# Scratch tile placement in the Newton refinement of the reciprocal square root used by the closing RMS norm

A Trainium2 kernel in Tile, reviewed for correctness before it was run.

## The reference

~~~python
import jax, jax.numpy as jnp
from jax import lax
import numpy as np
D_MODEL = 1024
BATCH = 1
SEQ = 512
DEPTH = 1
DEC_BATCH = 8
DEC_SEQ = 1
PAST_LEN = 4096
PAGE_SIZE = 128
RET_DK = 256
RET_HEADS = D_MODEL // 256
RET_DV = 2 * RET_DK
RET_QK = RET_HEADS * RET_DK
RET_V = RET_HEADS * RET_DV
RET_CHUNK = 128
ROPE_BASE = 10000.0
GM_GROUPS = 4
GM_WIDTH = D_MODEL
GM_CG = GM_WIDTH // GM_GROUPS
GM_CHUNK = 128
D_FF = ((8 * D_MODEL // 3 + 255) // 256) * 256
EPS = 1e-6
D_IN = 2 * RET_QK + 2 * RET_V + 2 * GM_WIDTH + 2 * D_MODEL
SPLIT_IDX = (
    RET_QK,
    2 * RET_QK,
    2 * RET_QK + RET_V,
    2 * RET_QK + 2 * RET_V,
    2 * RET_QK + 2 * RET_V + GM_WIDTH,
    2 * RET_QK + 2 * RET_V + 2 * GM_WIDTH,
    2 * RET_QK + 2 * RET_V + 2 * GM_WIDTH + D_MODEL,
)
kernel_name = "retention_gmlp_hybrid_step"
def rms_norm(x, g):
    xf = x.astype(jnp.float32)
    y = xf * lax.rsqrt(jnp.mean(xf * xf, axis=-1, keepdims=True) + EPS)
    return (y * g.astype(jnp.float32)).astype(x.dtype)
def head_rms(x):
    xf = x.astype(jnp.float32)
    return xf * lax.rsqrt(jnp.mean(xf * xf, axis=-1, keepdims=True) + EPS)
def layer_norm(x, g, b):
    xf = x.astype(jnp.float32)
    mu = jnp.mean(xf, axis=-1, keepdims=True)
    xc = xf - mu
    y = xc * lax.rsqrt(jnp.mean(xc * xc, axis=-1, keepdims=True) + EPS)
    return (y * g.astype(jnp.float32) + b.astype(jnp.float32)).astype(x.dtype)
def rotary(x, pos):
    half = x.shape[-1] // 2
    inv = ROPE_BASE ** (-jnp.arange(half, dtype=jnp.float32) / half)
    ang = pos[:, None] * inv[None, :]
    cos = jnp.cos(ang)[None, :, None, :]
    sin = jnp.sin(ang)[None, :, None, :]
    x1 = x[..., :half].astype(jnp.float32)
    x2 = x[..., half:].astype(jnp.float32)
    return jnp.concatenate([x1 * cos - x2 * sin, x1 * sin + x2 * cos], axis=-1)
def retention(q, k, v, state0):
    B, T, H, DK = q.shape
    DV = v.shape[-1]
    L = min(T, RET_CHUNK)
    nc = T // L
    lg = jnp.log1p(-jnp.exp2(-5.0 - jnp.arange(H, dtype=jnp.float32)))
    n = jnp.arange(L, dtype=jnp.float32)
    diff = n[:, None] - n[None, :]
    intra_decay = jnp.where(diff[None] >= 0,
                            jnp.exp(jnp.maximum(diff, 0.0)[None] * lg[:, None, None]), 0.0)
    q_decay = jnp.exp((n + 1.0)[:, None] * lg[None, :])[None, :, :, None]
    k_decay = jnp.exp((L - 1.0 - n)[:, None] * lg[None, :])[None, :, :, None]
    chunk_decay = jnp.exp(L * lg)[None, :, None, None]
    def to_chunks(a):
        return a.reshape(B, nc, L, H, a.shape[-1]).transpose(1, 0, 2, 3, 4)
    def step(state, qkv):
        qc, kc, vc = qkv
        scores = jnp.einsum('bthd,bshd->bhts', qc, kc) * intra_decay[None]
        o = (jnp.einsum('bhts,bshv->bthv', scores, vc)
             + jnp.einsum('bthd,bhdv->bthv', qc, state) * q_decay)
        new_state = chunk_decay * state + jnp.einsum('bthd,bthv->bhdv', kc * k_decay, vc)
        return new_state, o
    state, o = lax.scan(step, state0, (to_chunks(q), to_chunks(k), to_chunks(v)))
    o = o.transpose(1, 0, 2, 3, 4).reshape(B, T, H, DV)
    return o, state
def chunk_gmlp(u, v, gm_ws, gm_bs):
    B, T, _ = v.shape
    L = min(T, GM_CHUNK)
    nc = T // L
    vc = v.reshape(B, nc, L, GM_GROUPS, GM_CG)
    ws = jnp.tril(gm_ws[:, :L, :L])
    bias = gm_bs[:, :L].T[None, None, :, :, None]
    mixed = jnp.einsum('gts,bnsgc->bntgc', ws, vc) + bias
    return u * mixed.reshape(B, T, GM_WIDTH)
def hybrid_layer(x, ret_state0, pos, norm_mix_g, w_in, w_ret_o, gm_ln_g, gm_ln_b,
                 gm_ws, gm_bs, w_gm_o, w_o, norm_ffn_g, w_ffn_in, w_ffn_down):
    B, T, _ = x.shape
    xn = rms_norm(x, norm_mix_g)
    z = xn @ w_in
    q, k, v, g, gu, gv, a_ret, a_gm = jnp.split(z, SPLIT_IDX, axis=-1)
    q = rotary(q.reshape(B, T, RET_HEADS, RET_DK), pos)
    k = rotary(k.reshape(B, T, RET_HEADS, RET_DK), pos) * (RET_DK ** -0.5)
    v = v.reshape(B, T, RET_HEADS, RET_DV).astype(jnp.float32)
    o, new_state = retention(q, k, v, ret_state0.astype(jnp.float32))
    o = head_rms(o).reshape(B, T, RET_V)
    branch_ret = (jax.nn.silu(g.astype(jnp.float32)) * o).astype(x.dtype) @ w_ret_o
    gu = jax.nn.gelu(gu)
    gv = layer_norm(jax.nn.gelu(gv), gm_ln_g, gm_ln_b)
    branch_gm = chunk_gmlp(gu, gv, gm_ws, gm_bs) @ w_gm_o
    m = jax.nn.sigmoid(a_ret) * branch_ret + jax.nn.sigmoid(a_gm) * branch_gm
    h = x + (m @ w_o).astype(x.dtype)
    hn = rms_norm(h, norm_ffn_g)
    f_gate, f_up = jnp.split(hn @ w_ffn_in, 2, axis=-1)
    h = h + ((jax.nn.silu(f_gate) * f_up) @ w_ffn_down).astype(x.dtype)
    return h, new_state, gv
def setup_inputs(seed: int = 0) -> dict:
    key = jax.random.key(seed)
    ks = jax.random.split(key, 20)
    nrm = lambda k, shape, s: jax.random.normal(k, shape, jnp.float32) * s
    return {
        "x_prompt": nrm(ks[0], (BATCH, SEQ, D_MODEL), 1.0),
        "x_sample": nrm(ks[1], (DEC_BATCH, DEC_SEQ, D_MODEL), 1.0),
        "state_ret": nrm(ks[2], (DEPTH, DEC_BATCH, RET_HEADS, RET_DK, RET_DV), 0.5),
        "norm_mix_g": 1.0 + nrm(ks[3], (DEPTH, D_MODEL), 0.05),
        "w_in": nrm(ks[4], (DEPTH, D_MODEL, D_IN), D_MODEL ** -0.5),
        "w_ret_o": nrm(ks[5], (DEPTH, RET_V, D_MODEL), RET_V ** -0.5),
        "gm_ln_g": 1.0 + nrm(ks[6], (DEPTH, GM_WIDTH), 0.05),
        "gm_ln_b": nrm(ks[7], (DEPTH, GM_WIDTH), 0.02),
        "gm_ws": nrm(ks[8], (DEPTH, GM_GROUPS, GM_CHUNK, GM_CHUNK), GM_CHUNK ** -0.5),
        "gm_bs": 1.0 + nrm(ks[9], (DEPTH, GM_GROUPS, GM_CHUNK), 0.1),
        "w_gm_o": nrm(ks[10], (DEPTH, GM_WIDTH, D_MODEL), GM_WIDTH ** -0.5),
        "w_o": nrm(ks[11], (DEPTH, D_MODEL, D_MODEL), D_MODEL ** -0.5),
        "norm_ffn_g": 1.0 + nrm(ks[12], (DEPTH, D_MODEL), 0.05),
        "w_ffn_in": nrm(ks[13], (DEPTH, D_MODEL, 2 * D_FF), D_MODEL ** -0.5),
        "w_ffn_down": nrm(ks[14], (DEPTH, D_FF, D_MODEL), D_FF ** -0.5),
        "norm_final_g": 1.0 + nrm(ks[15], (D_MODEL,), 0.05),
    }
def reference(x_prompt, x_sample, state_ret, norm_mix_g, w_in, w_ret_o, gm_ln_g, gm_ln_b,
              gm_ws, gm_bs, w_gm_o, w_o, norm_ffn_g, w_ffn_in, w_ffn_down, norm_final_g):
    pos_prompt = jnp.arange(SEQ, dtype=jnp.float32)
    pos_sample = PAST_LEN + jnp.arange(DEC_SEQ, dtype=jnp.float32)
    hp, hs = x_prompt, x_sample
    ret_p, ret_s, gmv_s = [], [], []
    for l in range(DEPTH):
        w = (norm_mix_g[l], w_in[l], w_ret_o[l], gm_ln_g[l], gm_ln_b[l], gm_ws[l], gm_bs[l],
             w_gm_o[l], w_o[l], norm_ffn_g[l], w_ffn_in[l], w_ffn_down[l])
        zero_state = jnp.zeros((BATCH, RET_HEADS, RET_DK, RET_DV), jnp.float32)
        hp, sp, _ = hybrid_layer(hp, zero_state, pos_prompt, *w)
        hs, ss, vs = hybrid_layer(hs, state_ret[l], pos_sample, *w)
        ret_p.append(sp)
        ret_s.append(ss)
        gmv_s.append(vs)
    y_prompt = rms_norm(hp, norm_final_g)
    y_sample = rms_norm(hs, norm_final_g)
    ret_state_prompt = jnp.stack(ret_p)
    ret_state_sample = jnp.stack(ret_s)
    gm_v_sample = jnp.stack(gmv_s)
    return (y_prompt, y_sample, ret_state_prompt, ret_state_sample, gm_v_sample)
_drawn_inputs = setup_inputs
def setup_inputs(seed=0):
    import zlib
    import numpy as np
    out = dict(_drawn_inputs(seed))
    spreads = {}
    factors = {'gm_ln_b': 2.874}
    for name, (base, spread) in spreads.items():
        noise = np.random.default_rng([zlib.crc32(name.encode()), seed]).standard_normal(out[name].shape)
        drawn = base * np.exp(spread * noise) if base else spread * noise
        out[name] = __import__('jax').numpy.asarray(drawn.astype(out[name].dtype))
    for name, factor in factors.items():
        out[name] = (out[name] * factor).astype(out[name].dtype)
    return out
~~~

## The kernel before

This version deadlocked:

~~~text
DeadlockException: Deadlock detected!
Tile rr_t_13146 (needed by I-13147, InstTensorScalarPtr from kernel.py::111) is waiting for a slot of tag 'stat' of pool 'tmp' (bufs=4); all of that tag's slots are held by rr_v_13123, rr_v_13142, rr_y_13122, rr_y_13141.
If the tiles on a line above must be live at the same time, raise bufs= for their tag or give some of them another tag.
  line 855, in kernel: with tile.TileContext(nc, schedule_with_timeline_sim=True) as tc:
~~~

Parts that the change does not touch are left out, as marked.

~~~python
from contextlib import ExitStack, nullcontext
import concourse.bass as bass
import concourse.tile as tile
from concourse import mybir
from concourse._compat import with_exitstack
F32 = mybir.dt.float32
F32R = mybir.dt.float32r
I32 = mybir.dt.int32
AF = mybir.ActivationFunctionType
ALU = mybir.AluOpType
P = 128
D = 1024
KT = D // P
NP = 512
NS = 8
T = NP + NS
HT = T // 2
H = 4
DK = 256
DV = 512
NC = 4
G = 4
NF = 2816 // P
PAST = 4096
EPS = 1e-6
NBIG = 24
NACT = 10
NTMP = 5
NWARM = 16
def halves(ap):
    return ap.rearrange("p (a b) -> p a b", a=2)
@with_exitstack
def step_kernel(ctx: ExitStack, tc: tile.TileContext, io):
    nc = tc.nc
    const = ctx.enter_context(tc.tile_pool(name="const", bufs=1))
    wp = ctx.enter_context(tc.tile_pool(name="wp", bufs=2))
    wpools = {"wraw": [wp] * 3, "whi": [wp] * 2, "wlo": [wp] * 2}
    wturn = dict.fromkeys(wpools, 0)
    big = ctx.enter_context(tc.tile_pool(name="big", bufs=NBIG))
    tmp = ctx.enter_context(tc.tile_pool(name="tmp", bufs=NTMP))
    small = ctx.enter_context(tc.tile_pool(name="small", bufs=3))
    dram = ctx.enter_context(tc.tile_pool(name="dram", bufs=1, space=bass.MemoryType.DRAM))
    psm = ctx.enter_context(tc.tile_pool(name="psm", bufs=2, space=bass.MemoryType.PSUM))
    psa = ctx.enter_context(tc.tile_pool(name="psa", bufs=4, space=bass.MemoryType.PSUM))
    def ttile(name):
        return tmp.tile([P, T], F32, name=name, tag="tmp")
    def pair(name):
        return big.tile([P, 2, T], F32R, name=name, tag="big")
    def wide(name, dt=F32):
        return big.tile([P, 2, T], dt, name=name, tag="big")
    def flat(t):
        return t.rearrange("p a b -> p (a b)")[:, 0:D]
    def acc_psum(name):
        return psm.tile([P, 2, 512], F32, name=name, tag="mm")
    def aux(name):
        return psa.tile([P, 512], F32, name=name, tag="aux")
    def ev(ps):
        return ps[:, :, 0:HT]
    def wtile(kind, dt=F32R):
        pools = wpools[kind]
        pool = pools[wturn[kind] % len(pools)]
        wturn[kind] += 1
        return pool.tile([P, 8 * P], dt, name=kind, tag=kind, bufs=pools.count(pool))
    def split(hi, lo, src, hi_eng=None, lo_eng=None):
        if hi_eng is None:
            nc.scalar.copy(out=hi, in_=src)
        else:
            hi_eng.tensor_copy(out=hi, in_=src)
        (lo_eng or nc.vector).tensor_tensor(out=lo, in0=src, in1=hi.bitcast(F32), op=ALU.subtract)
    def weights(src, n, cuts=()):
        raw, hi, lo = wtile("wraw", F32), wtile("whi"), wtile("wlo")
        at = [0, *cuts, n]
        for a, b in zip(at, at[1:]):
            sl = slice(a * P, b * P)
            nc.sync.dma_start(out=raw[:, sl], in_=src[:, sl])
            split(hi[:, sl], lo[:, sl], raw[:, sl])
        return hi, lo
    def product(ps, w, at, x, first, last, fs=(0, 1)):
        sl = slice(at * P, (at + 1) * P)
        wh, wl = w[0][:, sl], w[1][:, sl]
        for n, (a, k) in enumerate(((wh, 0), (wh, 1), (wl, 0))):
            for f in fs:
                nc.tensor.matmul(
                    (ps[f] if isinstance(ps, list) else ps[:, f])[:, 0:HT], a, x[:, k, f * HT : (f + 1) * HT],
                    start=first and n == 0, stop=last and n == 2,
                )
    def small_rsqrt(v, n, parts=P):
        i0 = small.tile([P, 16], I32, name="rs_i0")[:parts, 0:n]
        y = small.tile([P, 16], I32, name="rs_y")[:parts, 0:n]
        t = small.tile([P, 16], F32, name="rs_t")[:parts, 0:n]
        nc.vector.tensor_scalar(out=i0, in0=v.bitcast(I32), scalar1=1, scalar2=None, op0=ALU.logical_shift_right)
        nc.vector.tensor_scalar(out=y, in0=i0, scalar1=-1.0, scalar2=float(0x5F3759DF), op0=ALU.mult, op1=ALU.add)
        y = y.bitcast(F32)
        for _ in range(3):
            nc.vector.scalar_tensor_tensor(out=t, in0=y, scalar=-0.5, in1=y, op0=ALU.mult, op1=ALU.mult)
            nc.vector.tensor_tensor(out=t, in0=t, in1=v, op=ALU.mult)
            nc.vector.scalar_tensor_tensor(out=y, in0=t, scalar=1.5, in1=y, op0=ALU.add, op1=ALU.mult)
        return y
    def stile(name, dt=F32):
        return tmp.tile([P, T], dt, name=name, tag="stat", bufs=4)
    def rsqrt_table(after):
        one = small.tile([P, 1], F32, name="one", bufs=1)
        nc.scalar.activation(out=one, in_=after[:, 0:1], func=AF.Abs_reciprocal_sqrt)
    def newton_guess(ps, scale, n):
        y, v = (stile(f"rr_{x}")[:, 0:n] for x in "yv")
        nc.vector.tensor_scalar(out=v, in0=ps, scalar1=scale, scalar2=EPS, op0=ALU.mult, op1=ALU.add)
        nc.scalar.activation(out=y, in_=v, func=AF.Abs_reciprocal_sqrt)
        return v, y
    def newton_step(out, v, y, n):
        t = stile("rr_t")[:, 0:n]
        nc.vector.scalar_tensor_tensor(out=t, in0=y, scalar=-0.5, in1=y, op0=ALU.mult, op1=ALU.mult)
        nc.vector.tensor_tensor(out=t, in0=t, in1=v, op=ALU.mult)
        nc.vector.scalar_tensor_tensor(out=out, in0=t, scalar=1.5, in1=y, op0=ALU.add, op1=ALU.mult)
    def row_rstd(out, ps, width):
        y, v, t = (stile(f"rr_{x}") for x in "yvt")
        for f in range(2):
            nc.vector.tensor_scalar(
                out=v[:, f * HT : (f + 1) * HT], in0=ps[f][:, 0:HT], scalar1=1.0 / width, scalar2=EPS,
                op0=ALU.mult, op1=ALU.add,
            )
        root = nc.scalar.activation(out=y, in_=v, func=AF.Abs_reciprocal_sqrt)
        nc.vector.scalar_tensor_tensor(out=t, in0=y, scalar=-0.5, in1=y, op0=ALU.mult, op1=ALU.mult)
        nc.vector.tensor_tensor(out=t, in0=t, in1=v, op=ALU.mult)
        nc.vector.scalar_tensor_tensor(out=out, in0=t, scalar=1.5, in1=y, op0=ALU.add, op1=ALU.mult)
        return root
    def add_square(acc, src, first, add=None):
        q = acc if first else stile("sqr")
        nc.scalar.activation(out=q, in_=src, func=AF.Square)
        if not first:
            (add or nc.gpsimd).tensor_tensor(out=acc, in0=acc, in1=q, op=ALU.add)
    def row_sums(acc):
        pr = [stile(f"sq{x}", F32R) for x in "hl"]
        split(pr[0], pr[1], acc)
        out = []
        for f in range(2):
            ps = aux("ps_ss")
            for k in range(2):
                nc.tensor.matmul(
                    ps[:, 0:HT], ones_r, pr[k][:, f * HT : (f + 1) * HT], start=k == 0, stop=k == 1
                )
            out.append(ps)
        return out
    def scaled_split(pr, src, g):
        nc.scalar.activation(out=pr[:, 0, :], in_=src, func=AF.Copy, scale=g)
        nc.vector.scalar_tensor_tensor(
            out=pr[:, 1, :], in0=src, scalar=g, in1=pr[:, 0, :].bitcast(F32), op0=ALU.mult, op1=ALU.subtract
        )
    ones_r = const.tile([P, P], F32R, name="ones_r")
    nc.vector.memset(ones_r.bitcast(F32), 1.0)
    ones_f = const.tile([P, P], F32, name="ones_f")
    nc.vector.memset(ones_f, 1.0)
    gains = const.tile([P, 3, KT], F32, name="gains")
    nc.gpsimd.dma_start(out=gains, in_=io["gains"])
    def load(name, shape, src):
        t = pa.tile(shape, F32, name=name)
        nc.sync.dma_start(out=t, in_=src)
        return t
    rstd = const.tile([P, T], F32, name="rstd")
    sq = const.tile([P, T], F32, name="sq")
    ident = const.tile([P, P], F32, name="ident")
    first = ExitStack()
    pa = first.enter_context(tc.tile_pool(name="pa", bufs=1))
    dec = first.enter_context(tc.tile_pool(name="dec", bufs=1))
    xg = []
    xs = []
    def x_load(kt):
        xs.append(ttile("xt") if kt < 4 else pa.tile([P, T], F32, name="xt", tag="rope", bufs=4))
        nc.sync.dma_start(out=xs[kt], in_=io["xT"][kt * P : (kt + 1) * P, :])
    def x_split(kt):
        xg.append(pair(f"xg{kt}"))
        scaled_split(xg[kt], xs[kt], gains[:, 0, kt : kt + 1])
    def z_tile(m, name, w=None):
        w = w or weights(io["w_in"][m], KT)
        ps = acc_psum(name)
        for kt in range(KT):
            product(ps, w, kt, xg[kt], kt == 0, kt == KT - 1)
        return ps
    warm = ttile("warm")[:, 0:HT].bitcast(F32R)
    nc.vector.memset(warm.bitcast(F32), 1.0)
    ps = aux("ps_warm")
    for _ in range(NWARM):
        nc.tensor.matmul(ps[:, 0:HT], ones_r, warm, start=True, stop=True)
    rsqrt_table(ones_f)
    x_load(0)
    w_first = [weights(io["w_in"][0], KT, (2, 4))]
    x_split(0)
    x_load(1)
    x_load(2)
    x_split(1)
    x_split(2)
    w_first.append(weights(io["w_in"][1], KT, (4,)))
    for kt in range(3, KT):
        x_load(kt)
        x_split(kt)
    for kt in range(KT):
        add_square(sq, xs[kt], kt == 0)
    cos_r = load("cos_r", [P, T], io["cos"])
    sin_r = load("sin_r", [P, T], io["sin"])
    nc.sync.dma_start(out=ident, in_=io["ident"])
    kdec = load("kdec", [P, NC * H], io["kdec"])
    def first_stats():
        row_rstd(rstd, row_sums(sq), D)
        nc.vector.tensor_tensor(out=cos_r, in0=cos_r, in1=rstd, op=ALU.mult)
        nc.vector.tensor_tensor(out=sin_r, in0=sin_r, in1=rstd, op=ALU.mult)
    scratch = [dram.tile([NS, 4, P], F32, name=f"qks{h}") for h in range(H)]
    br = []
    def unscaled(base, name):
        raw = wide(f"{name}raw")
        for i in range(2):
            ps = z_tile(base + i, f"{name}{i}", w_first and w_first.pop(0))
            nc.scalar.copy(out=halves(raw[:, i, :]), in_=ev(ps))
        return raw
    def rotated(base, name, raw=None):
        def turns(i, src):
            c, s = (pa.tile([P, T], F32, name=f"r{x}", tag="rope", bufs=4) for x in "cs")
            nc.vector.tensor_tensor(out=halves(c), in0=src, in1=halves(cos_r), op=ALU.mult)
            nc.vector.tensor_tensor(out=halves(s), in0=src, in1=halves(sin_r), op=ALU.mult)
            return c, s
        if raw is not None:
            (a, c), (b, d) = (turns(i, halves(raw[:, i, :])) for i in range(2))
        else:
            (a, c), (b, d) = (turns(i, ev(z_tile(base + i, f"{name}{i}"))) for i in range(2))
        out = wide(f"{name}f")
        nc.gpsimd.tensor_tensor(out=out[:, 0, :], in0=a, in1=d, op=ALU.subtract)
        nc.gpsimd.tensor_tensor(out=out[:, 1, :], in0=c, in1=b, op=ALU.add)
        return out
    def gate_out(h, gated):
        for m2 in range(KT // 2):
            w = weights(io["w_ret_o"][h, m2], 8)
            for s in range(2):
                ps = acc_psum("ps_ro")
                for j in range(NC):
                    product(ps, w, 4 * s + j, gated[j], j == 0, j == NC - 1)
                if h == 0:
                    if s == 0:
                        br.append(wide(f"br{m2}"))
                    nc.scalar.copy(out=halves(br[m2][:, s, :]), in_=ev(ps))
                else:
                    dst = halves(br[m2][:, s, :])
                    nc.vector.tensor_tensor(out=dst, in0=ev(ps), in1=dst, op=ALU.add)
    def head(h, prev, dec):
        gamma = 1.0 - 2.0 ** (-5 - h)
        q_raw = k_raw = None
        if h == 0:
            q_raw = unscaled(0, "q")
            k_raw = unscaled(8, "k")
            first_stats()
        qf = rotated(2 * h, "q", q_raw)
        qh, ql = wide("qh", F32R), wide("ql", F32R)
        split(qh[:, :, 0:NP], ql[:, :, 0:NP], qf[:, :, 0:NP])
        qks = small.tile([P, 4, NS], F32, name="qks", bufs=2)
        nc.vector.tensor_copy(out=qks[:, 0:2, :], in_=qf[:, :, NP:T])
        if prev is not None:
            prev.stats()
        kf = rotated(8 + 2 * h, "k", k_raw)
        kh, kl = wide("kh", F32R), wide("kl", F32R)
        split(kh[:, :, 0:NP], kl[:, :, 0:NP], kf[:, :, 0:NP])
        nc.vector.tensor_scalar(
            out=qks[:, 2:4, :], in0=kf[:, :, NP:T], scalar1=DK**-0.5, scalar2=None, op0=ALU.mult
        )
        dtab = pa.tile([P, NP], F32, name="dtab")
        nc.sync.dma_start(out=dtab, in_=io["dec"][h])
        kth, ktl = wide("kth", F32R), wide("ktl", F32R)
        def keys_by_token():
            for c2 in range(2):
                ps = aux("ps_kt")
                for cc in range(2):
                    c = 2 * c2 + cc
                    for d in range(2):
                        nc.tensor.transpose(
                            out=ps[:, cc * DK + d * P : cc * DK + (d + 1) * P],
                            in_=kf[:, d, c * P : (c + 1) * P], identity=ident,
                        )
                for cc in range(2):
                    c = 2 * c2 + cc
                    src = ps[:, cc * DK : (cc + 1) * DK]
                    dst = slice(cc * DK, (cc + 1) * DK)
                    g = kdec[:, h * NC + c : h * NC + c + 1]
                    nc.scalar.activation(out=kth[:, c2, dst], in_=src, func=AF.Copy, scale=g)
                    nc.vector.scalar_tensor_tensor(
                        out=ktl[:, c2, dst], in0=src, scalar=g, in1=kth[:, c2, dst].bitcast(F32),
                        op0=ALU.mult, op1=ALU.subtract,
                    )
        sch = wide("sch", F32R), wide("sch2", F32R)
        scl = wide("scl", F32R), wide("scl2", F32R)
        def score(s, k):
            return (sch, scl)[k][s // 2][:, s % 2, 0 : NP - s * P]
        def scores(s):
            n = NP - s * P
            ps = aux("ps_sc")
            i = 0
            for d in range(2):
                for a, b in ((kh, qh), (kh, ql), (kl, qh)):
                    nc.tensor.matmul(
                        ps[:, 0:n], a[:, d, s * P : (s + 1) * P], b[:, d, s * P : NP], start=i == 0, stop=i == 5
                    )
                    i += 1
            st = ttile("sct")
            nc.vector.tensor_tensor(out=st[:, 0:n], in0=ps[:, 0:n], in1=dtab[:, 0:n], op=ALU.mult)
            split(score(s, 0), score(s, 1), st[:, 0:n])
        vt = [wide(f"vt{i}", F32R) for i in range(4)]
        vs = small.tile([P, NC, NS], F32, name="vs", bufs=2)
        def vtile(c, k):
            return vt[2 * (c // 2) + k][:, c % 2, 0:DV]
        def value(j):
            pv = z_tile(16 + 4 * h + j, "ps_v")
            vf = ttile("vf")
            nc.vector.tensor_tensor(out=halves(vf), in0=ev(pv), in1=halves(rstd), op=ALU.mult)
            nc.vector.tensor_copy(out=vs[:, j, :], in_=vf[:, NP:T])
            return vf
# ... lines 311 to 328 left out
        row = small.tile([4 * NS, P], F32, name="row", bufs=2)
# ... lines 330 to 349 left out
        os_ = small.tile([P, NC, NS], F32, name="os_", bufs=2)
        qkb = []
        def sample(b):
            S = dec.tile([P, NC, DK], F32, name="S", bufs=3)
            nc.sync.dma_start(out=S, in_=io["st"][b, h].rearrange("p (j d) -> p j d", j=NC))
            if b % 2 == 0:
                qkb.append(dec.tile([P, 2, 2, DK], F32, name="qkb", bufs=2))
# ... lines 357 to 360 left out
            kv = dec.tile([P, NC, DK], F32, name="kv", bufs=2)
# ... lines 362 to 365 left out
            for j in range(NC):
                junk = dec.tile([P, DK], F32, name="junk", bufs=1)
# ... lines 368 to 416 left out
        class Gating:
            def stats(self, pool=True):
                s = stile("oss")
                nc.scalar.activation(out=s, in_=of[0][:, 0, :], func=AF.Square)
                for j in range(1, NC):
                    q = stile("osq")
                    nc.scalar.activation(out=q, in_=of[j // 2][:, j % 2, :], func=AF.Square)
                    nc.vector.tensor_tensor(out=s, in0=s, in1=q, op=ALU.add)
                self.ro = stile("ro")
                self.root = row_rstd(self.ro, row_sums(s), DV)
                self.times = None if pool else nc.vector
# ... lines 428 to 447 left out
    wq = ctx.enter_context(tc.tile_pool(name="wq", bufs=2))
# ... lines 449 to 454 left out
    def gmlp(gp):
        gvt = [flat(wide(f"gvt{c}")) for c in range(NC)]
        gvs = gp.tile([NS, D], F32, name="gvs")
        for j in range(KT):
            pv = z_tile(56 + j, "ps_gv")
            if j == 0:
                gating.stats(pool=False)
            t = ttile("gvf")
            nc.vector.tensor_tensor(out=halves(t), in0=ev(pv), in1=halves(rstd), op=ALU.mult)
            with tc.issue_after(gating.root.ins) if j == 0 else nullcontext():
# ... lines 465 to 478 left out
        def bload(name, shape, src):
            t = gp.tile(shape, F32, name=name)
            nc.sync.dma_start(out=t, in_=src.partition_broadcast(P))
            return t
        bst = ttile("bst")[:, 0 : G * P]
        nc.sync.dma_start(out=bst, in_=io["bs"].partition_broadcast(P))
        ws00 = bload("ws00", [P, 2 * G], io["ws00"])
        lngb = gp.tile([P, 2, KT], F32, name="lngb")
        nc.sync.dma_start(out=lngb, in_=io["lngb"])
        lnr = gp.tile([NS, 2, D], F32, name="lnr")
        nc.sync.dma_start(out=lnr, in_=io["lnr"].partition_broadcast(NS))
        wst = gp.tile([P, G, P], F32, name="wst")
# ... lines 491 to 494 left out
        wsh = gp.tile([P, G, P], F32R, name="wsh")
        wsl = gp.tile([P, G, P], F32R, name="wsl")
# ... lines 497 to 500 left out
        bias = gp.tile([P, KT, P], F32, name="bias")
# ... lines 502 to 507 left out
        mv = gp.tile([P, NC + 1, 2], F32, name="mv")
        nc.vector.memset(mv, 1.0)
        ve = gp.tile([P, NC + 1], F32, name="ve")
        for c in range(NC + 1):
            v, parts = (gvs, NS) if c == NC else (gvt[c], P)
            st = small.tile([P, 2, 6], F32, name="bst6", bufs=2)
# ... lines 514 to 523 left out
        def ret_gate(i):
            s = ttile("sa")
            sig_gate(64 + i, "ps_ar", s)
            dst = br[i // 2][:, i % 2, :]
# ... lines 528 to 572 left out
        for j in range(KT):
            pu = z_tile(48 + j, "ps_gu")
            u = ttile("gu")
            nc.vector.tensor_tensor(out=halves(u), in0=ev(pu), in1=halves(rstd), op=ALU.mult)
            nc.scalar.activation(out=u, in_=u, func=AF.Gelu_apprx_tanh)
# ... lines 578 to 583 left out
    with tc.tile_pool(name="gp", bufs=1) as gp:
# ... lines 585 to 587 left out
    for i in range(KT):
        w = weights(io["w_gm_o"][i], KT)
        ps = acc_psum("ps_gm")
        for kt in range(KT):
            product(ps, w, kt, gm[kt], kt == 0, kt == KT - 1)
        s = ttile("ms")
        nc.vector.tensor_tensor(out=halves(s), in0=ev(ps), in1=halves(sg[i // 2][:, i % 2, :]), op=ALU.mult)
        nc.gpsimd.tensor_tensor(out=s, in0=s, in1=br[i // 2][:, i % 2, :], op=ALU.add)
# ... lines 596 to 598 left out
    ORDER = "a s1 b s2 s3 s4 d".split()
    MEETS = dict(a=0, s1=1, b=2, d=6, s4=3, s3=5, s2=4)
    fp = ctx.enter_context(tc.tile_pool(name="fp", bufs=1))
    def sum_weights(src):
# ... lines 603 to 609 left out
        s13 = block(wp.tile([P, 8 * P], F32, name="s13", tag="wraw", bufs=3))
# ... lines 611 to 613 left out
        ab = block(wq.tile([P, 8 * P], F32, name="ab", tag="wraw", bufs=2))
        nc.sync.dma_start(out=ab, in_=src[:, 2:4])
        d = fp.tile([P, 4 * P], F32, name="d", bufs=1)
# ... lines 617 to 619 left out
        s24 = block(fp.tile([P, 8 * P], F32, name="s24", bufs=1))
# ... lines 621 to 623 left out
        w["d"] = tuple(wq.tile([P, 4 * P], F32R, name=f"wd{x}") for x in "hl")
# ... lines 625 to 687 left out
    hs = fp.tile([P, KT, T], F32, name="hs")
    sq = const.tile([P, T], F32, name="sq")
    for _ in range(4):
        nc.tensor.matmul(aux("ps_mark")[:, 0:HT], ones_r, mm[0][:, 0, 0:HT], start=True, stop=True)
    for i in range(KT):
        xt = ttile("xr")
        nc.sync.dma_start(out=xt, in_=io["xT"][i * P : (i + 1) * P, :])
        w = weights(io["w_o"][i], KT)
# ... lines 696 to 710 left out
    rstd = const.tile([P, T], F32, name="rstd")
    act = []
    L, R = slice(0, HT), slice(HT, T)
    def ffn_in(i):
        a, b = ttile("fa"), ttile("fb")
        def seen(s, bank):
            if s == "a":
# ... lines 718 to 743 left out
    def ffn_down(k0, n, last=False):
        for i in range(KT - last):
            ps = acc_psum("ps_fd")
            down(ps, down_weights(i, k0, n), k0, n)
            hi = hs[:, i, :]
            t = ttile("fd")
            nc.vector.tensor_tensor(out=halves(t), in0=ev(ps), in1=halves(rstd), op=ALU.mult)
            nc.vector.tensor_tensor(out=hi, in0=hi, in1=t, op=ALU.add)
# ... lines 752 to 755 left out
    for n in (8, 8, 6):
# ... lines 757 to 759 left out
        if k0 + n == NF:
            sq = const.tile([P, T], F32, name="sq")
# ... lines 762 to 771 left out
    def evict(f):
        cols = half(f)
        t = ttile("fd")[:, 0:HT]
        nc.vector.tensor_tensor(out=t, in0=ps[f][:, 0:HT], in1=rstd[:, cols], op=ALU.mult)
        done = nc.vector.tensor_tensor(out=hi[:, cols], in0=t, in1=hi[:, cols], op=ALU.add)
        q = ttile("sq")[:, 0:HT]
        nc.scalar.activation(out=q, in_=hi[:, cols], func=AF.Square)
        nc.scalar.activation(out=hi[:, cols], in_=hi[:, cols], func=AF.Copy, scale=gains[:, 2, i : i + 1])
# ... lines 780 to 785 left out
    def scaled_out(f, v, y, parts):
        r = ttile("r3")[:, 0:HT]
        newton_step(r, v, y, HT)
        for k, m in parts:
# ... lines 790 to 804 left out
def kernel(**inputs):
# ... lines 806 to 852 left out
    io = {k: nc.dram_tensor(f"in_{k}", v.shape, F32, kind="ExternalInput").ap() for k, v in arrays.items()}
    io |= {k: nc.dram_tensor(f"out_{k}", s, F32, kind="ExternalOutput").ap() for k, s in outs.items()}
# ... lines 855 to 868 left out
~~~

## The change

The final RMS norm runs by column halves. `newton_guess` forms the mean square plus epsilon and a table estimate, and `newton_step` later refines the estimate into the row scale `r3`. Both halves' `v` and `y` stay live in the four `stat` slots until refinement, so the scratch product `t` of `newton_step` now comes from the five-slot `tmp` tag. The arithmetic, the tile shape and every pool size stay as they were.

~~~diff
--- before.py
+++ after.py
@@ -106,9 +106,9 @@
         nc.vector.tensor_scalar(out=v, in0=ps, scalar1=scale, scalar2=EPS, op0=ALU.mult, op1=ALU.add)
         nc.scalar.activation(out=y, in_=v, func=AF.Abs_reciprocal_sqrt)
         return v, y
     def newton_step(out, v, y, n):
-        t = stile("rr_t")[:, 0:n]
+        t = ttile("rr_t")[:, 0:n]
         nc.vector.scalar_tensor_tensor(out=t, in0=y, scalar=-0.5, in1=y, op0=ALU.mult, op1=ALU.mult)
         nc.vector.tensor_tensor(out=t, in0=t, in1=v, op=ALU.mult)
         nc.vector.scalar_tensor_tensor(out=out, in0=t, scalar=1.5, in1=y, op0=ALU.add, op1=ALU.mult)
     def row_rstd(out, ps, width):
~~~

## The check

The check is the build for the chip, then a run in the instruction-level simulator with its race detector on. The run must end, and the outputs must be finite and agree with the reference within bounds. The ways it can end:

A. it passes
B. a data race: two accesses to the same memory (SBUF, PSUM or DRAM) that nothing orders, a PSUM bank conflict among them
C. a semaphore race: a wait that different increments can meet, or an increment or clear that is not ordered with a wait and can change what the wait sees
D. deadlock or hang: instructions wait on each other for ever, whether the build finds the cycle, the simulator stops, or the run times out
E. NaN or inf turns up in an output or on the way
F. wrong values: finite, but they differ from the reference by more than the check allows
G. a read of memory that was never written or still holds another tile's data, or an access out of bounds
H. the build refuses the kernel: no space, an operand or instruction that the hardware rules do not allow, or a check of the builder such as low-precision accumulation
I. the chip stops the program with an error

## The review, before the run

**Slots of `stat` (bufs=4).** The message for the earlier version names the holders: `rr_y_13122`, `rr_v_13123`, `rr_y_13141` and `rr_v_13142`. That is one pair per half, four of four. Each pair is released only after `newton_step` reads it for the last time, and that step needed a fifth slot for `rr_t_13146`. With `t = ttile("rr_t")[:, 0:n]` the step asks nothing of `stat`. The demand there peaks at four, and each pair is freed by its own step.

**Where the step sits.** Tile 13142 is followed by two instructions of `newton_guess` (13143, 13144). Number 13145 fits `r = ttile("r3")`, and 13146 was `rr_t`. So the blocked call is the first `scaled_out`, directly after the second guess. Only one waiting tile was listed, so no other tag was reported short of slots at that point.

**Slots of `tmp` (bufs=NTMP=5).** This is the place to count.
- `evict(f)` takes `fd` and `sq`. `fd` dies at the add into `hi[:, cols]`. `sq` should die when the sum of squares has taken it, which precedes the guess of that half. Neither can depend on a later `r3`.
- First writes in `scaled_out` go `rr_t`, then `r3`, because `out=r` is written by the third instruction of the step. One call needs two slots.
- `rr_t` is freed by that third instruction. `r3` lives until the loop over `parts` has read it.
- The second call adds its own `rr_t` and `r3`. The peak is `r3`, `rr_t`, `r3`: three of five. Even if the `sq` tiles of both halves were still held, the count would be five, and those two drain without help from the step.

No cycle appears: every `tmp` holder waits only on earlier work or on its own consumers. An output tile drawn from `tmp` inside `parts` would be freed by its DMA, so it delays rather than blocks.

**Other callers.** `row_rstd` has its own `t` in `stat` and does not call `newton_step`, so `first_stats` and `Gating.stats` are unchanged. A hidden call near `ffn_in` would add one short-lived slot beside `fa` and `fb`. Two trips' `fa` and `fb` plus one `rr_t` is five, which still fits.

**Ordering and races.** The three VectorE instructions write and read `t`, and the framework orders them and the slot reuse by tile. The Trainium skill's VectorE page says in-order issue alone does not make a same-engine read safe; here the framework generates the wait. No raw semaphore is visible in the changed path.

**Shape and dtype.** `ttile` and `stile` both give `[P, T]` F32, so `[:, 0:n]` with n = 260 is the same view. The first instruction writes all 260 columns before any read. No unwritten or stale bytes are read.

**Space.** No `bufs` value changed and the `tmp` tag already had this tile size, so SBUF does not grow. The earlier build got as far as scheduling.

**PSUM.** Nothing changed. A half is 260 fp32, or 1040 bytes, inside one 2 KiB bank.

**Numerics.** `t = -0.5*y*y`, then `t*v`, then `(t + 1.5)*y` is the Newton step for the inverse square root. `v` contains EPS, so it is positive and no NaN arises. `evict` squares `hi` before scaling it by `gains[:, 2, ...]`, which is the right order. The final output is `hi*gain*r`.

**Least trust.** The hidden parts of `evict` and `scaled_out` deserve the least. This tail never ran in the preceding version, so an error in its column ranges, its accumulation or a manual ordering edge would show only now. The visible lines are consistent and the tail's other tiles had already obtained slots.

Chances: A 0.82, B 0.02, C 0.01, D 0.07, E 0.01, F 0.04, G 0.01, H 0.02, I 0.00.

Forecast: A

## The result

The version passed the check. It also gave the right result on a Trainium2 chip.

## Why

The earlier version decides the cause. Its message names `rr_t_13146`, needed by I-13147 at line 111, as the waiter. The hunk header puts line 111 at the first `scalar_tensor_tensor` of `newton_step`, so the `rr_t` of `row_rstd` is not the one concerned.

In code order the holders come first: `rr_y_13122` and `rr_v_13123`, then `rr_y_13141` and `rr_v_13142`, then the waiter `rr_t_13146`. Each y and v pair matches one call of `newton_guess`. `stile` has `bufs=4`, and tiles of one tag are first written in code order, so both pairs took their slots before `rr_t`.

A pair is freed when its own `newton_step` has read `v` in the second instruction and `y` in the third. Both come after the first instruction, which could not start without a fifth `stat` slot. The other pair is freed only by a later step. The waiter therefore waited for tiles whose last readers stood behind it.

The change moves only that scratch tile: `t = ttile("rr_t")[:, 0:n]`. The step now asks nothing of `stat`, whose demand here stays at the two pairs. The version then built, ran to its end and gave right values. The two versions differ in this one line, so the line is what removed the deadlock.

The new risk lies in `tmp`. `scaled_out` creates `r = ttile("r3")` before the step. Its first write is the step's third instruction, which also reads `t`. One step therefore needs two `tmp` slots together.

The first writes go `rr_t`, then `r3`. With only one `tmp` slot free and the rest held until `r3` is used, `rr_t` would take it. `r3`, written later, would wait for a slot, and `rr_t` is freed only by the instruction that writes `r3`. That cycle was not run.

With `NTMP = 5` there is room by the visible lines. `fd` ends at the add that produces `done`. Two steps with both `r3` tiles still live need at most three slots while one `rr_t` is live. The two `sq` tiles of `evict` would bring the count to five. Hidden lines may add tiles, so five is a count of the visible ones.

`t` and `r` cannot share bytes during the step. `t` is released only after the third instruction has read it, and that same instruction makes the first write of `r`. The framework orders the three VectorE instructions through `t`.

The numbers do not change. `ttile` and `stile` both give `[P, T]` F32, the slice `[:, 0:n]` is the same, and the first instruction fills it before any read. The formula is still `t = -0.5*y*y`, then `t*v`, then `(t + 1.5)*y`.

SBUF does not grow: no `bufs` changed, and `tmp` already held tiles of this size.

The evidence does not settle how many `tmp` slots were occupied at the tightest moment, whether `rr_t` delayed other `tmp` work, or whether a fifth `stat` slot would have served as well (not run).

## On a chip

A simulator pass leaves open whether the table estimate from `Abs_reciprocal_sqrt` and the waits between the dependent VectorE instructions behave alike on silicon; the Trainium skill's VectorE page says such a read can be stale on the chip without a wait. The refinement in `newton_step` shrinks the error of the estimate, and the run on the chip gave the right result. That the refinement shrinks the error rests on the code, the stale read on the skill page, and the right result on the chip run; nothing shown gives the cost in time.

## The review in hindsight

The forecast was right. The deciding step was the slot count: two pairs fill `stat`, the step now takes its scratch from `tmp`, and "First writes in `scaled_out` go `rr_t`, then `r3`" gives two slots per call and a peak of three, or five with both `sq` tiles held. That checked the tag that received the tile as well as the one that lost it.

One sentence was wrong: "the tail's other tiles had already obtained slots." `r3` is first written by the third instruction of the blocked step, so it had no slot in the earlier version, as the review's own order of first writes shows. The remark that only one waiting tile was listed is true, but it does not prove that `tmp` had room, because the earlier step asked `tmp` for only one slot and never reached that write. The forecast did not need the wrong sentence, since the `tmp` count stands without it.

## What to carry to other kernels

When a scratch tile moves to another tag to end a slot deadlock, count the receiving tag again at each instruction from the tile's first write to its last read, at every caller, with every tile of that tag that is live there or first written there. Take the order of first writes, not of the creating calls, and ask for each holder which later instruction frees it. A deadlock message reports where the earlier version stopped; it does not vouch for tiles first written after that point.
